# A change to a kernel

A Trainium2 kernel in raw Bass. Each change is traced through the code before it is run; then its result is given, and at the end why.

## The inputs

From the reference program:

~~~python
D_MODEL = 1024
BATCH = 1
SEQ = 512
DEPTH = 1
MIX_WIDTH = D_MODEL
FOURIER_WIDTH = MIX_WIDTH // 2
N_FOURIER_GROUPS = 4
FOURIER_GROUP = FOURIER_WIDTH // N_FOURIER_GROUPS
N_DIFF_HEADS = 4
DIFF_V_DIM = (MIX_WIDTH - FOURIER_WIDTH) // N_DIFF_HEADS
DIFF_QK_DIM = DIFF_V_DIM // 2
Q_WIDTH = N_DIFF_HEADS * 2 * DIFF_QK_DIM
V_WIDTH = N_DIFF_HEADS * DIFF_V_DIM
IN_COLS = FOURIER_WIDTH + 2 * Q_WIDTH + V_WIDTH
Q_BLOCK = 128
N_BUCKETS = 32
MAX_DISTANCE = 128
N_EXPERTS = 32
TOP_K = 4
D_FF = D_MODEL
SWIGLU_ALPHA = 1.702
SWIGLU_LIMIT = 7.0
MOE_BLOCK = 128
EPS = 1e-6
kernel_name = "hybrid_fourier_diffattn_moe_block"
_drawn_inputs = setup_inputs
def setup_inputs(seed: int = 0) -> dict:
    key = jax.random.key(seed)
    ks = jax.random.split(key, 24)
    f32 = jnp.float32
    L, D = DEPTH, D_MODEL
    nrm = lambda k, shape, s: jax.random.normal(k, shape, f32) * s
    return {
        "x": nrm(ks[0], (BATCH, SEQ, D), 1.0),
        "c": nrm(ks[1], (BATCH, D), 1.0),
        "w_ada": nrm(ks[2], (L, D, 6 * D), D ** -0.5),
        "b_ada": nrm(ks[3], (L, 6 * D), 0.1),
        "g_mix": 1.0 + nrm(ks[4], (L, D), 0.05),
        "w_in": nrm(ks[5], (L, D, IN_COLS), D ** -0.5),
        "w_fourier": nrm(ks[6], (L, N_FOURIER_GROUPS, FOURIER_GROUP, FOURIER_GROUP), FOURIER_GROUP ** -0.5),
        "q_norm_g": 1.0 + nrm(ks[7], (L, DIFF_QK_DIM), 0.05),
        "k_norm_g": 1.0 + nrm(ks[8], (L, DIFF_QK_DIM), 0.05),
        "lambda_q1": nrm(ks[9], (L, DIFF_QK_DIM), 0.1),
        "lambda_k1": nrm(ks[10], (L, DIFF_QK_DIM), 0.1),
        "lambda_q2": nrm(ks[11], (L, DIFF_QK_DIM), 0.1),
        "lambda_k2": nrm(ks[12], (L, DIFF_QK_DIM), 0.1),
        "g_subln": 1.0 + nrm(ks[13], (L, DIFF_V_DIM), 0.05),
        "w_out": nrm(ks[14], (L, MIX_WIDTH, D), MIX_WIDTH ** -0.5),
        "rel_bias": nrm(ks[15], (N_BUCKETS, N_DIFF_HEADS), 0.5),
        "g_ffn": 1.0 + nrm(ks[16], (L, D), 0.05),
        "w_router": nrm(ks[17], (L, D, N_EXPERTS), D ** -0.5),
        "b_router": nrm(ks[18], (L, N_EXPERTS), 0.01),
        "w1": nrm(ks[19], (L, N_EXPERTS, D, 2 * D_FF), D ** -0.5),
        "b1": nrm(ks[20], (L, N_EXPERTS, 2 * D_FF), 0.02),
        "w2": nrm(ks[21], (L, N_EXPERTS, D_FF, D), D_FF ** -0.5),
        "b2": nrm(ks[22], (L, N_EXPERTS, D), 0.02),
    }
def setup_inputs(seed=0):
    import zlib
    import numpy as np
    out = dict(_drawn_inputs(seed))
    spreads = {}
    factors = {'q_norm_g': 4.398,
     'k_norm_g': 4.345,
     'lambda_q1': 24.9,
     'lambda_k1': 31.008,
     'lambda_k2': 33.04,
     'b_router': 3.31,
     'b1': 6.949,
     'b2': 8.0,
     'lambda_q2': 8.0}
    for name, (base, spread) in spreads.items():
        noise = np.random.default_rng([zlib.crc32(name.encode()), seed]).standard_normal(out[name].shape)
        drawn = base * np.exp(spread * noise) if base else spread * noise
        out[name] = __import__('jax').numpy.asarray(drawn.astype(out[name].dtype))
    for name, factor in factors.items():
        out[name] = (out[name] * factor).astype(out[name].dtype)
    return out
~~~

## The kernel

This version passes the check below. Parts that the changes do not touch are left out, as marked.

~~~python
import math
import numpy as np
import concourse.bass as bass
from concourse import mybir
from contextlib import ExitStack
F32 = mybir.dt.float32
BF16 = mybir.dt.bfloat16
I32 = mybir.dt.int32
U32 = mybir.dt.uint32
ALU = mybir.AluOpType
ACT = mybir.ActivationFunctionType
AX = mybir.AxisListType
P = 128
D = 1024
S = 512
KD = D // P
NT = S // P
HEADS = 4
GROUPS = 4
DQK = 64
DV = 128
COLS = 2048
NBUCKET = 32
REL = 2 * S - 1
TW = S + (NT - 1) * P
NE = 32
TOPK = 4
SLOTS = 64
HALF = D // 2
MAXBLK = 64
NA = S * TOPK
EPS = 1e-6
LAM_INIT = 0.8 - 0.6 * math.exp(-0.3 * 0)
LIMIT = 7.0
ALPHA = 1.702
C_ID, C_ONE, C_UP, C_BLK = 0, 128, 256, 384
C_IOTA, C_THR, C_UEX, C_UIN, C_BI = 512, 544, 552, 648, 744
C_END = C_BI + MAXBLK + 1
SMALL_RING = 2048
def bass_encoder_block(nc, A, out):
    x_v = A["x"].rearrange("b (t p) d -> p (b t) d", p=P)
# ... lines 42 to 48 left out
    x1_dram = nc.dram_tensor("x1_dram", (S, D), F32).ap()
    h2_dram = nc.dram_tensor("h2_dram", (2 * S, HALF), F32).ap()
    y_dram = nc.dram_tensor("y_dram", (2 * NA, HALF), F32).ap()
    slot_dram = nc.dram_tensor("slot_dram", (SLOTS * MAXBLK, 1), I32).ap()
    bias_dram = nc.dram_tensor("bias_dram", (HEADS, REL + 1), F32).ap()
    skew_dram = nc.dram_tensor("skew_dram", (P, HEADS, REL + 1), F32).ap()
    ctx = ExitStack()
    with ctx:
        def sb(name, shape, dt=F32):
            return ctx.enter_context(nc.sbuf_tensor(name, shape, dt))
        def sem(name):
            return ctx.enter_context(nc.semaphore(name))
        WA = sb("WA", [P, 24576])
        WB = sb("WB", [P, 24576])
        WORK = sb("WORK", [P, 6144])
        cst = sb("cst", [P, C_END])
        cint = sb("cint", [P, 20], I32)
        mod = sb("mod", [P, 48])
        prm = sb("prm", [P, 64])
        vec = sb("vec", [P, 56])
        pcol = sb("pcol", [P, 15])
        brow = sb("brow", [1, NE])
# ... lines 71 to 73 left out
        gate = sb("gate", [P, NT, TOPK])
        gdense = sb("gdense", [P, NT, NE])
        table = sb("table", [1, NE + 1], I32)
        gcur = sb("gcur", [P, 1], I32)
        scur = sb("scur", [P, 1], I32)
        bank = [ctx.enter_context(nc.psum_tensor(f"bank{i}", [P, 512], F32)) for i in range(8)]
        ident = cst[:, C_ID:C_ID + P]
        ones = cst[:, C_ONE:C_ONE + P]
        upper = cst[:, C_UP:C_UP + P]
        blocks64 = cst[:, C_BLK:C_BLK + P]
        def k3(ap, n):
            return ap.rearrange("p (a n) -> p a n", n=n)
# ... lines 86 to 101 left out
        wr = k3(WB[:, 12032:12288], NE)
        xn2 = k3(WB[:, 4096:8192], D)
        mixT = k3(WB[:, 12288:16384], S)
        w_out = k3(WB[:, 16384:24576], D)
        h2T = k3(WB[:, 16384:20480], S)
        ebuf = [k3(b, S) for b in (WORK[:, 0:1024], WORK[:, 1024:2048], WB[:, 23552:24576])]
        aT = WORK[:, 2048:6144].rearrange("p (b k n) -> p b k n", b=2, k=NT)
        wf = WB[:, 13824:14336]
# ... lines 110 to 119 left out
        lgt = k3(WORK[:, rt0:rt0 + 128], NE)
        top = k3(WORK[:, rt0 + 128:rt0 + 160], 8)
        topi = k3(WORK[:, rt0 + 160:rt0 + 192], 8).bitcast(U32)
        topf = k3(WORK[:, rt0 + 192:rt0 + 208], TOPK)
        member = k3(WORK[:, rt0 + 208:rt0 + 336], NE)
        place = k3(WORK[:, rt0 + 336:rt0 + 464], NE)
        dest = WORK[:, rt0 + 464:rt0 + 480]
        desti = WORK[:, rt0 + 480:rt0 + 496].bitcast(I32)
        destr = WORK[:, rt0 + 496:rt0 + 512].bitcast(I32)
        onehot = WORK[:, rt0 + 512:rt0 + 1024].rearrange("p (t k e) -> p t k e", t=NT, k=TOPK)
        picked = WORK[:, rt0 + 1024:rt0 + 1536].rearrange("p (t k e) -> p t k e", t=NT, k=TOPK)
        empty = WORK[:, 1024:1056].bitcast(I32)
        slots = WORK[:, 1056:1056 + MAXBLK].bitcast(I32)
        slotq = WORK[:, 1120:1120 + MAXBLK].bitcast(I32)
        blkt = WORK[0:96, 1184:1184 + MAXBLK + 1]
        cntc = WORK[0:NE, 1250:1251]
        nbt = WORK[0:NE, 1252:1259]
        nbc = WORK[0:NE, 1260:1261]
        nbw = WORK[0:NE, 1264:1264 + P]
        expr = WORK[:, 1392:1424]
# ... lines 140 to 176 left out
        in_small = sem("in_small")
# ... lines 178 to 183 left out
        in_dft = sem("in_dft")
        in_wout = sem("in_wout")
        in_b1 = sem("in_b1")
        in_slots = sem("in_slots")
        in_w = [[sem(f"in_w{b}_{j}") for j in range(8)] for b in range(2)]
        bias_out = sem("bias_out")
        skew_out = sem("skew_out")
        empty_out = sem("empty_out")
        x1_out = sem("x1_out")
        h2_out = sem("h2_out")
        slot_out = sem("slot_out")
        out_done = [sem(f"out_done{i}") for i in range(2)]
        prm_tr = sem("prm_tr")
        bias_mm = sem("bias_mm")
# ... lines 198 to 206 left out
        pv_mm = sem("pv_mm")
        oss_mm = sem("oss_mm")
# ... lines 209 to 211 left out
        out_mm = sem("out_mm")
        h2_tr = sem("h2_tr")
        logit_mm = sem("logit_mm")
        rank_mm = sem("rank_mm")
        first_mm = sem("first_mm")
        x_tr = sem("x_tr")
        up_mm = [sem(f"up_mm{i}") for i in range(2)]
        act_tr = sem("act_tr")
        down_half = sem("down_half")
# ... lines 221 to 224 left out
        v_chain = sem("v_chain")
# ... lines 226 to 240 left out
        x1_ok = sem("x1_ok")
        h2_ok = sem("h2_ok")
        h2T_v = sem("h2T_v")
        lgt_ok = sem("lgt_ok")
        dif_ok = sem("dif_ok")
        member_ok = sem("member_ok")
        nb_ok = sem("nb_ok")
        table_ok = sem("table_ok")
        dest_ok = sem("dest_ok")
        idx_ok = sem("idx_ok")
        glu_ok = sem("glu_ok")
        lin_ok = sem("lin_ok")
        act_ok = sem("act_ok")
# ... lines 254 to 276 left out
        h2T_a = sem("h2T_a")
        gexp_ok = sem("gexp_ok")
        sig_ok = sem("sig_ok")
        xT_ok = sem("xT_ok")
        actT_ok = sem("actT_ok")
        grow_ok = sem("grow_ok")
        p_chain = sem("p_chain")
        empty_ok = sem("empty_ok")
        b1_ok = sem("b1_ok")
        gcur_ok = sem("gcur_ok")
        gfirst_ok = sem("gfirst_ok")
        gathered = sem("gathered")
        scattered = sem("scattered")
# ... lines 290 to 296 left out
        PAIRS = NE // 2
        NSMALL = 6
        @block.sync
        def _(sp):
# ... lines 301 to 303 left out
            def load_ada(pair):
                for i in range(2):
                    sp.dma_start(wada[i], wada_v[:, :, (2 * pair + i) * D:(2 * pair + i + 1) * D]).then_inc(in_ada[i], 16)
# ... lines 307 to 325 left out
            def load_w1(e, b, n):
                sp.dma_start(w1b[b][:, 8 * n:8 * n + 8, :], w1_v[:, e, :, 512 * n:512 * n + 512])\
                    .then_inc(in_w[b][(n % 2) * 2 + n // 2], 16)
            def load_w2(e, b, part, half):
                k0 = half * 4 + part * 2
                sp.dma_start(w2b[b][:, k0:k0 + 2, :], w2_v[:, e, k0:k0 + 2, :])\
                    .then_inc(in_w[b][4 + part * 2 + half], 16)
# ... lines 333 to 337 left out
            sp.wait_ge(row_mm, 3)
            sp.dma_start(wr, wr_v).then_inc(in_wr, 16)
            sp.wait_ge(prob_tr, 16)
            sp.dma_start(w_out[:, KD - 1:KD, :], wout_v[:, KD - 1:KD, :]).then_inc(in_wout, 16)
            sp.wait_ge(pv_mm, HEADS)
            for r in range(3):
                sp.dma_start(b1raw[32 * r:32 * r + 32, :], A["b1"].rearrange("l e n -> (l e) n")).then_inc(in_b1, 16)
            sp.wait_ge(mixo_ok, HEADS)
            for part in range(2):
                for half in range(2):
                    load_w2(0, 0, part, half)
            for t in range(NT):
                sp.wait_ge(x1_ok, t + 1)
                sp.dma_start(x1_dram.rearrange("(t p) d -> p t d", p=P)[:, t, :], x[:, t, :]).then_inc(x1_out, 16)
                sp.wait_ge(h2_ok, t + 1)
                sp.dma_start(h2_dram.rearrange("(t p h) d -> p t (h d)", p=P, h=2)[:, t, :], xn2[:, t, :]).then_inc(h2_out, 16)
            sp.wait_ge(x1_out, 16 * NT)
            sp.wait_ge(h2_out, 16 * NT)
            sp.wait_ge(logit_mm, 1)
            for n in (0, 2, 1, 3):
                load_w1(1, 1, n)
            for part in range(2):
                for half in range(2):
                    load_w2(1, 1, part, half)
            sp.wait_ge(slot_out, 16 * NT * TOPK)
            for half in range(2):
                sp.dma_start(slots[64 * half:64 * half + 64, :], slot_dram.rearrange("(s b) o -> s (b o)", b=MAXBLK))\
                    .then_inc(in_slots, 16)
            sp.wait_ge(table_ok, 1)
            with sp.Fori(1, PAIRS) as i:
                for b in range(2):
                    last = sp.value_load(table[0:1, bass.ds(2 * i - 1 + b, 1)], min_val=1, max_val=MAXBLK)
                    e = 2 * i + b
                    def underway(j):
                        if j >= 3:
                            sp.wait_ge(in_w[b][j - 3], 16 * (i + 1))
                        else:
                            sp.wait_ge(in_w[1 - b][j + 5], 16 * (i + b))
                    sp.wait_ge(table_ok, 1)
                    for j, (used, n) in enumerate(((up_mm[0], 0), (up_mm[0], 2), (up_mm[1], 1), (up_mm[1], 3))):
                        sp.wait_ge(used, last)
# ... lines 379 to 398 left out
        def _(pe):
# ... lines 400 to 482 left out
            def modulation_row(r):
                pe.wait_ge(diag_ok, r + 1)
                if r >= 1:
                    pe.wait_ge(row_ok, r)
                for c in range(2):
                    last = pe.matmul(bank[6 + c][:, :], ones, diag[:, c * 512:(c + 1) * 512], start=True, stop=True)
                last.then_inc(row_mm, 1)
# ... lines 490 to 492 left out
            for n in range(16 + 6):
# ... lines 494 to 516 left out
                if n >= 6 and n % 4 == 2 and n <= 18:
# ... lines 518 to 523 left out
                    for k in range(NT):
                        last = pe.matmul(bank[6][:, :], v[:, k, hh * DV:(hh + 1) * DV],
                                         aT[:, hh % 2, k, :], start=(k == 0), stop=(k == NT - 1))
                    last.then_inc(pv_mm, 1)
            pe.wait_ge(mixo_ok, HEADS)
            pe.wait_ge(in_wout, 32)
            for i in range(8):
                if i >= 4:
                    pe.wait_ge(x1_ok, (i - 4) // 2 + 1)
                for k in range(KD):
                    last = pe.matmul(bank[i % 4][:, :], mixT[:, k, (i // 2) * P:(i // 2 + 1) * P],
                                     w_out[:, k, (i % 2) * 512:(i % 2) * 512 + 512], start=(k == 0), stop=(k == KD - 1))
                last.then_inc(out_mm, 1)
            pe.wait_ge(h2_ok, NT)
            for j in range(KD):
                if j >= 4:
                    pe.wait_ge(h2T_v if j % 2 else h2T_a, (j - 4) // 2 + 1)
                for t in range(NT):
                    last = pe.transpose(bank[j % 4][:, t * P:(t + 1) * P], xn2[:, t, j * P:(j + 1) * P], ident)
                last.then_inc(h2_tr, 1)
            pe.wait_ge(h2T_a, KD // 2)
            pe.wait_ge(h2T_v, KD // 2)
            pe.wait_ge(in_wr, 16)
            for t in range(NT):
                for k in range(KD):
                    pe.matmul(bank[4][:, t * NE:(t + 1) * NE], h2T[:, k, t * P:(t + 1) * P], wr[:, k, :],
                              start=(k == 0), stop=False)
                last = pe.matmul(bank[4][:, t * NE:(t + 1) * NE], ones[0:1, :], brow[0:1, :], start=False, stop=True)
            last.then_inc(logit_mm, 1)
            pe.wait_ge(member_ok, 1)
            for t in range(NT):
                for u in range(t + 1):
                    pe.matmul(bank[5][:, t * NE:(t + 1) * NE], upper if u == t else ones, member[:, u, :],
                              start=(u == 0), stop=(u == t))
            for t in range(NT):
                last = pe.matmul(bank[6][0:NE, 0:1], member[:, t, :], ones[:, 0:1], start=(t == 0), stop=(t == NT - 1))
            last.then_inc(rank_mm, 1)
            pe.wait_ge(nb_ok, 1)
            pe.matmul(bank[7][:, 0:NE + 1], nbw, upper[0:NE, 0:NE + 1], start=True, stop=True)
            pe.matmul(bank[3][0:96, 0:1], cst[0:NE, C_UEX:C_UEX + 96], nbc, start=True, stop=True)
            pe.matmul(bank[3][0:96, 1:2], cst[0:NE, C_UIN:C_UIN + 96], nbc, start=True, stop=True).then_inc(first_mm, 1)
            def turn_rows(b):
                pe.wait_ge(gathered, 16 * (b + 1))
                for c in range(4):
                    last = pe.transpose(bank[2][:, c * P:(c + 1) * P], xg[:, c * P:(c + 1) * P], ident)
                last.then_inc(x_tr, 1)
            def expert_block(b, buf, nth):
# ... lines 571 to 573 left out
                for part in range(2):
                    for half in range(2):
                        pe.wait_ge(ready[2 * part + half], 16 * nth)
                        n = 2 * half + part
                        o = bank[part][64 * half:64 * half + 64, :]
# ... lines 579 to 632 left out
        def output_root(act, h):
            act.wait_ge(oss_mm, h + 1)
            act.activation(qk[:, 4 + h, :], bank[7][:, :], ACT.Sqrt, bias=oeps, scale=1.0 / DV).then_inc(o_root, 1)
        @block.scalar
        def _(act):
# ... lines 638 to 655 left out
            def qk_norm_root(g):
                act.wait_ge(qkss_mm, g + 1)
                if g >= 2:
                    act.wait_ge(qk_ok, g - 1)
                act.activation(ebuf[1][:, g % 2, :], bank[4 + g % 2][:, :], ACT.Ln, bias=epsc, scale=1.0 / DQK)\
                    .then_inc(qk_ln, 1)
                act.wait_ge(qk_ln, g + 1)
                act.activation(ebuf[1][:, g % 2, :], ebuf[1][:, g % 2, :], ACT.Exp, scale=-0.5).then_inc(qk_root, 1)
# ... lines 664 to 692 left out
            for n in range(16 + 6):
# ... lines 694 to 709 left out
                if 2 <= n <= 17:
# ... lines 711 to 713 left out
                    if h >= 2:
                        act.wait_ge(pv_mm, h - 1)
                    act.activation(aT[:, h % 2, :, qt * P:(qt + 1) * P],
                                   bank[4 + i % 2][:, :].rearrange("p (k q) -> p k q", k=NT), ACT.Copy)\
# ... lines 718 to 720 left out
            for t in range(NT):
                act.wait_ge(x1_ok, t + 1)
                act.activation(xn2[:, t, :], x[:, t, :], ACT.Square, accum_out=ssq2[:, t:t + 1]).then_inc(sq2_ok, 1)
                act.wait_ge(sq2_ok, t + 1)
                act.activation(rstd2[:, t:t + 1], ssq2[:, t:t + 1], ACT.Sqrt, bias=epsc, scale=1.0 / D)\
                    .then_inc(root2_ok, 1)
            for j in range(0, KD, 2):
                act.wait_ge(h2_tr, j + 1)
                act.activation(h2T[:, j, :], bank[j % 4][:, :], ACT.Copy).then_inc(h2T_a, 1)
            act.wait_ge(dif_ok, 1)
            act.activation(gate[:, :, :], gate[:, :, :], ACT.Exp).then_inc(gexp_ok, 1)
            def copy_rows():
                act.activation(WORK[:, 512:1024], bank[2][:, :], ACT.Copy).then_inc(xT_ok, 1)
            act.wait_ge(x_tr, 1)
            copy_rows()
            act.wait_ge(table_ok, 1)
            total = act.value_load(table[0:1, NE:NE + 1], min_val=NE, max_val=MAXBLK)
            with act.Fori(0, total) as b:
# ... lines 739 to 752 left out
        def _(dve):
            count = [0]
            def link(ins):
                count[0] += 1
                ins.then_inc(v_chain, 1)
                dve.wait_ge(v_chain, count[0])
# ... lines 759 to 810 left out
            def qk_norm(g):
                dve.wait_ge(qk_root, g + 1)
                r = ebuf[1][:, g % 2, :]
                dve.scalar_tensor_tensor(out=qk[:, g, :], in0=qk[:, g, :], scalar=qg[:, g // 4:g // 4 + 1], in1=r,
                                         op0=ALU.mult, op1=ALU.mult).then_inc(qk_ok, 1)
# ... lines 816 to 828 left out
            def output_norm(h):
                dve.wait_ge(o_root, h + 1)
                link(dve.reciprocal(qk[:, 4 + h, :], qk[:, 4 + h, :]))
                dve.scalar_tensor_tensor(out=mixT[:, 4 + h, :], in0=bank[6][:, :], scalar=gsub, in1=qk[:, 4 + h, :],
                                         op0=ALU.mult, op1=ALU.mult).then_inc(mixo_ok, 1)
# ... lines 834 to 858 left out
            dve.wait_ge(row_ok, 3)
            def residual(t):
                for c in range(2):
                    i = 2 * t + c
                    cs = slice(c * 512, (c + 1) * 512)
                    dve.wait_ge(out_mm, i + 1)
                    link(dve.tensor_tensor(xn2[:, t, cs], bank[i % 4][:, :], gate_row[:, cs], ALU.mult))
                dve.tensor_tensor(x[:, t, :], x[:, t, :], xn2[:, t, :], ALU.add).then_inc(x1_ok, 1)
            def modulate(t):
                dve.wait_ge(root2_ok, t + 1)
                link(dve.reciprocal(rstd2[:, t:t + 1], rstd2[:, t:t + 1]))
                link(dve.scalar_tensor_tensor(out=xn2[:, t, :], in0=x[:, t, :], scalar=rstd2[:, t:t + 1], in1=scale_row,
                                              op0=ALU.mult, op1=ALU.mult))
                dve.tensor_tensor(xn2[:, t, :], xn2[:, t, :], shift_row, ALU.add).then_inc(h2_ok, 1)
            for t in range(NT + 1):
                if t < NT:
                    residual(t)
                if t:
                    modulate(t - 1)
            for j in range(1, KD, 2):
                dve.wait_ge(h2_tr, j + 1)
                dve.tensor_copy(h2T[:, j, :], bank[j % 4][:, :]).then_inc(h2T_v, 1)
            dve.wait_ge(b1_ok, 1)
            dve.wait_ge(logit_mm, 1)
            link(dve.tensor_copy(lgt.rearrange("p t e -> p (t e)"), bank[4][:, 0:NT * NE]))
            for t in range(NT):
                link(dve.max(top[:, t, :], lgt[:, t, :]))
                link(dve.max_index(topi[:, t, :], top[:, t, :], lgt[:, t, :]))
            dve.tensor_tensor(gate[:, :, :], top[:, :, 0:TOPK], top[:, :, 0:1].to_broadcast([P, NT, TOPK]), ALU.subtract)\
                .then_inc(dif_ok, 1)
            link(dve.tensor_copy(topf, topi[:, :, 0:TOPK]))
            for t in range(NT):
                for k in range(TOPK):
                    last = dve.tensor_scalar(onehot[:, t, k, :], cst[:, C_IOTA:C_IOTA + NE], topf[:, t, k:k + 1], None,
                                             ALU.is_equal)
            link(last)
            dve.tensor_reduce(member, onehot.rearrange("p t k e -> p t e k"), axis=AX.X, op=ALU.add).then_inc(member_ok, 1)
            dve.wait_ge(gexp_ok, 1)
            link(dve.tensor_reduce(dest[:, 0:NT], gate[:, :, :], axis=AX.X, op=ALU.add))
            link(dve.reciprocal(dest[:, 0:NT], dest[:, 0:NT]))
# ... lines 899 to 902 left out
                                         .to_broadcast([P, TOPK, NE]), ALU.mult)
            link(last)
            link(dve.tensor_reduce(gdense[:, :, :], picked.rearrange("p t k e -> p t e k"), axis=AX.X, op=ALU.add))
            dve.wait_ge(rank_mm, 1)
            link(dve.tensor_copy(cntc, bank[6][0:NE, 0:1]))
            link(dve.tensor_scalar(nbt, cst[0:NE, C_THR:C_THR + 7], cntc, None, ALU.is_lt))
            link(dve.tensor_reduce(nbc, nbt, axis=AX.X, op=ALU.add))
            link(dve.tensor_scalar_add(nbc, nbc, 1.0))
            dve.tensor_scalar(nbw, ones[0:NE, :], nbc, None, ALU.mult).then_inc(nb_ok, 1)
            dve.wait_ge(first_mm, 1)
            link(dve.tensor_scalar(expr, bank[7][:, 0:NE], float(SLOTS), None, ALU.mult))
            dve.tensor_copy(table[0:1, :], bank[7][0:1, 0:NE + 1]).then_inc(table_ok, 1)
            link(dve.tensor_copy(lims, bank[3][0:96, 0:2]))
            bi = cst[0:96, C_BI:C_BI + MAXBLK + 1]
            link(dve.tensor_scalar(blkt, bi, lims[:, 0:1], None, ALU.is_ge))
            link(dve.scalar_tensor_tensor(out=own[:, :], in0=bi, scalar=lims[:, 1:2], in1=blkt, op0=ALU.is_lt, op1=ALU.mult))
            link(dve.tensor_tensor(place, bank[5][:, 0:NT * NE].rearrange("p (t e) -> p t e", e=NE),
                                   expr.rearrange("p (o e) -> p o e", o=1).to_broadcast([P, NT, NE]), ALU.add))
            for t in range(NT):
                last = dve.tensor_tensor(picked[:, t], onehot[:, t], place[:, t, :].rearrange("p (o e) -> p o e", o=1)
                                         .to_broadcast([P, TOPK, NE]), ALU.mult)
            link(last)
            link(dve.tensor_reduce(dest.rearrange("p (t k) -> p t k", k=TOPK), picked, axis=AX.X, op=ALU.add))
            link(dve.tensor_copy(desti, dest))
            def whole(i, n):
                return cint[:, i:i + 1].to_broadcast([P, n])
            link(dve.tensor_tensor(destr, desti, whole(17, NT * TOPK), ALU.bitwise_and))
            link(dve.tensor_scalar(destr, destr, MAXBLK, None, ALU.mult))
            link(dve.tensor_tensor(desti, desti, whole(18, NT * TOPK), ALU.logical_shift_right))
            dve.tensor_tensor(destr, destr, desti, ALU.add).then_inc(dest_ok, 1)
            dve.wait_ge(in_slots, 32)
            link(dve.tensor_tensor(slotq, slots, whole(19, MAXBLK), ALU.logical_shift_right))
            link(dve.tensor_scalar(slotq, slotq, S - 1, 2, ALU.min, ALU.mult))
            link(dve.memset(gidx[:, MAXBLK:MAXBLK + 1], 0))
            link(dve.memset(sidx[:, MAXBLK:MAXBLK + 1], 0))
            hc = whole(16, MAXBLK)
            link(dve.tensor_tensor(gidx[:, 0:MAXBLK], slotq, hc, ALU.add))
            link(dve.tensor_scalar(slots, slots, 2, None, ALU.mult))
            dve.tensor_tensor(sidx[:, 0:MAXBLK], slots, hc, ALU.add).then_inc(idx_ok, 1)
            dve.wait_ge(idx_ok, 1)
            total = dve.value_load(table[0:1, NE:NE + 1], min_val=NE, max_val=MAXBLK)
            with dve.Fori(0, total) as b:
                for part in range(2):
                    c = slice(256 * part, 256 * part + 256)
                    z = bank[part][:, :].rearrange("p (f two) -> p f two", two=2)
                    dve.wait_ge(up_mm[part], b + 1)
                    dve.tensor_scalar(glu[:, c], z[:, :, 0], LIMIT, None, ALU.min).then_inc(glu_ok, 1)
                    dve.tensor_scalar(lin[:, c], z[:, :, 1], LIMIT, -LIMIT, ALU.min, ALU.max).then_inc(lin_ok, 1)
                    dve.wait_ge(lin_ok, 4 * b + 1 + 2 * part)
                    dve.wait_ge(glu_ok, 2 * b + 1 + part)
# ... lines 953 to 984 left out
        def _(pool):
            count = [0]
            def link(ins):
                count[0] += 1
                ins.then_inc(p_chain, 1)
                pool.wait_ge(p_chain, count[0])
# ... lines 991 to 995 left out
                for j in range(KD):
                    last = pool.tensor_scalar(diag[:, j * P:(j + 1) * P], ident, cols[:, j:j + 1], None, ALU.mult)
                last.then_inc(diag_ok, 1)
            pool.wait_ge(pv_mm, HEADS)
            pool.wait_ge(oss_mm, HEADS)
            pool.memset(empty, NA).then_inc(empty_ok, 1)
            pool.wait_ge(empty_ok, 1)
            pool.dma_start(slot_dram.rearrange("(p n) o -> p (n o)", p=P), empty).then_inc(empty_out, 16)
            pool.wait_ge(empty_out, 16)
            pool.wait_ge(in_b1, 48)
            link(pool.tensor_copy(b1s, b1raw))
            link(pool.tensor_tensor(b1raw, b1raw, b1s, ALU.subtract))
            for r in range(1, 3):
                for q in range(r, 3):
                    rows = slice(32 * q, 32 * q + 32)
                    link(pool.tensor_copy(b1s[rows, :], b1raw[rows, :]))
                    if q > r:
                        link(pool.tensor_tensor(b1raw[rows, :], b1raw[rows, :], b1s[rows, :], ALU.subtract))
            pool.memset(scur[:, :], 0).then_inc(b1_ok, 1)
            pool.wait_ge(dest_ok, 1)
            pool.wait_ge(in_small, 16 * NSMALL)
            for i in range(NT * TOPK):
                pool.indirect_dma_start(slot_dram, bass.IndirectOffsetOnAxis(ap=destr[:, i:i + 1], axis=0),
                                        cint[:, i:i + 1], None).then_inc(slot_out, 16)
            def gather():
                pool.indirect_dma_start(xg, None, h2_dram, bass.IndirectOffsetOnAxis(ap=gcur[:, 0:1], axis=0),
                                        bounds_check=2 * S - 1, oob_is_err=False)\
                    .then_inc(gathered, 16)
            def choose(b):
                pool.tensor_copy(pick[:, :], own[:, bass.ds(b, 1)].to_broadcast([96, SLOTS])).then_inc(pick_ok, 1)
            def settled(since=idx_ok, value=1):
                pool.wait_ge(since, value)
            pool.wait_ge(idx_ok, 1)
            pool.wait_ge(h2_out, 16 * NT)
            pool.tensor_copy(gcur[:, :], gidx[:, 0:1]).then_inc(gfirst_ok, 1)
            pool.tensor_copy(scur[:, :], sidx[:, 0:1]).then_inc(ysb_free, 1)
            choose(0)
            pool.wait_ge(gfirst_ok, 1)
# ... lines 1034 to 1058 left out
_INS = ["x", "c", "w_ada", "b_ada", "g_mix", "w_in", "w_fourier", "q_norm_g", "k_norm_g", "lambda_q1", "lambda_k1",
        "lambda_q2", "lambda_k2", "g_subln", "w_out", "rel_bias", "g_ffn", "w_router", "b_router", "w1", "b1", "w2", "b2"]
_PACKED = ["c", "g_mix", "g_ffn", "b_ada", "q_norm_g", "k_norm_g", "g_subln", "lambda_q1", "lambda_k1", "lambda_q2",
           "lambda_k2"]
def tables():
    f = np.float32
    const = np.zeros((P, C_END), f)
# ... lines 1066 to 1072 left out
    const[0:NE, C_UEX:C_UEX + 96] = np.tile(e[:, None] < e[None, :], (1, 3))
    const[0:NE, C_UIN:C_UIN + 96] = np.tile(e[:, None] <= e[None, :], (1, 3))
    const[:, C_BI:C_BI + MAXBLK + 1] = np.arange(MAXBLK + 1)
    ci = np.zeros((P, 20), np.int32)
    p = np.arange(P)
    for t in range(NT):
        for k in range(TOPK):
            ci[:, t * TOPK + k] = (t * P + p) * TOPK + k
    ci[:, 16:20] = np.stack([p // SLOTS, np.full(P, SLOTS - 1), np.full(P, 6), np.full(P, 2)], 1)
    c = np.arange(DV)
    ang = 2 * np.pi * (np.outer(c, c) % DV) / DV
    chan = np.concatenate([np.cos(ang), np.sin(ang)], 1).astype(f)
# ... lines 1085 to 1098 left out
def kernel(**inputs):
# ... lines 1100 to 1115 left out
    A = {n: nc.dram_tensor(n, a.shape, mybir.dt.from_np(a.dtype), kind="ExternalInput").ap() for n, a in arrays.items()}
    out = nc.dram_tensor("out", (1, S, D), F32, kind="ExternalOutput").ap()
# ... lines 1118 to 1121 left out
~~~

## The check

Each version is built for the chip and then run in the instruction-level simulator with its race detector on. The run must end, and the outputs must be finite and agree with the reference within bounds. A version can fail by a data race, a semaphore race, a deadlock, NaN or inf, wrong values, a read of memory that it has not written, or a refusal by the build. The simulator fills memory that was never written with NaN and refuses most reads of bytes that still belong to an earlier tile.

## Change 1, to the kernel above

~~~diff
--- before.py
+++ after.py
@@ -35,7 +35,8 @@
 ALPHA = 1.702
 C_ID, C_ONE, C_UP, C_BLK = 0, 128, 256, 384
 C_IOTA, C_THR, C_UEX, C_UIN, C_BI = 512, 544, 552, 648, 744
-C_END = C_BI + MAXBLK + 1
+C_ASG = C_BI + MAXBLK + 1
+C_END = C_ASG + NT * TOPK
 SMALL_RING = 2048
 def bass_encoder_block(nc, A, out):
     x_v = A["x"].rearrange("b (t p) d -> p (b t) d", p=P)
@@ -49,7 +50,6 @@
     x1_dram = nc.dram_tensor("x1_dram", (S, D), F32).ap()
     h2_dram = nc.dram_tensor("h2_dram", (2 * S, HALF), F32).ap()
     y_dram = nc.dram_tensor("y_dram", (2 * NA, HALF), F32).ap()
-    slot_dram = nc.dram_tensor("slot_dram", (SLOTS * MAXBLK, 1), I32).ap()
     bias_dram = nc.dram_tensor("bias_dram", (HEADS, REL + 1), F32).ap()
     skew_dram = nc.dram_tensor("skew_dram", (P, HEADS, REL + 1), F32).ap()
     ctx = ExitStack()
@@ -62,7 +62,7 @@
         WB = sb("WB", [P, 24576])
         WORK = sb("WORK", [P, 6144])
         cst = sb("cst", [P, C_END])
-        cint = sb("cint", [P, 20], I32)
+        cint = sb("cint", [P, 4], I32)
         mod = sb("mod", [P, 48])
         prm = sb("prm", [P, 64])
         vec = sb("vec", [P, 56])
@@ -103,7 +103,7 @@
         xn2 = k3(WB[:, 4096:8192], D)
         mixT = k3(WB[:, 12288:16384], S)
         w_out = k3(WB[:, 16384:24576], D)
-        h2T = k3(WB[:, 16384:20480], S)
+        h2T = mixT
         ebuf = [k3(b, S) for b in (WORK[:, 0:1024], WORK[:, 1024:2048], WB[:, 23552:24576])]
         aT = WORK[:, 2048:6144].rearrange("p (b k n) -> p b k n", b=2, k=NT)
         wf = WB[:, 13824:14336]
@@ -128,7 +128,10 @@
         destr = WORK[:, rt0 + 496:rt0 + 512].bitcast(I32)
         onehot = WORK[:, rt0 + 512:rt0 + 1024].rearrange("p (t k e) -> p t k e", t=NT, k=TOPK)
         picked = WORK[:, rt0 + 1024:rt0 + 1536].rearrange("p (t k e) -> p t k e", t=NT, k=TOPK)
-        empty = WORK[:, 1024:1056].bitcast(I32)
+        dests = WORK[:, 1024:1024 + NT * TOPK]
+        destb = WORK[:, 1040:1040 + NT * TOPK]
+        slothot = k3(WORK[:, 1536:3584], P)
+        blkhot = k3(WORK[:, 0:NT * TOPK * MAXBLK], MAXBLK)
         slots = WORK[:, 1056:1056 + MAXBLK].bitcast(I32)
         slotq = WORK[:, 1120:1120 + MAXBLK].bitcast(I32)
         blkt = WORK[0:96, 1184:1184 + MAXBLK + 1]
@@ -184,14 +187,11 @@
         in_dft = sem("in_dft")
         in_wout = sem("in_wout")
         in_b1 = sem("in_b1")
-        in_slots = sem("in_slots")
         in_w = [[sem(f"in_w{b}_{j}") for j in range(8)] for b in range(2)]
         bias_out = sem("bias_out")
         skew_out = sem("skew_out")
-        empty_out = sem("empty_out")
         x1_out = sem("x1_out")
         h2_out = sem("h2_out")
-        slot_out = sem("slot_out")
         out_done = [sem(f"out_done{i}") for i in range(2)]
         prm_tr = sem("prm_tr")
         bias_mm = sem("bias_mm")
@@ -212,8 +212,10 @@
         out_mm = sem("out_mm")
         h2_tr = sem("h2_tr")
         logit_mm = sem("logit_mm")
+        count_mm = sem("count_mm")
         rank_mm = sem("rank_mm")
         first_mm = sem("first_mm")
+        slot_mm = sem("slot_mm")
         x_tr = sem("x_tr")
         up_mm = [sem(f"up_mm{i}") for i in range(2)]
         act_tr = sem("act_tr")
@@ -247,6 +249,7 @@
         nb_ok = sem("nb_ok")
         table_ok = sem("table_ok")
         dest_ok = sem("dest_ok")
+        slothot_ok = sem("slothot_ok")
         idx_ok = sem("idx_ok")
         glu_ok = sem("glu_ok")
         lin_ok = sem("lin_ok")
@@ -281,8 +284,8 @@
         actT_ok = sem("actT_ok")
         grow_ok = sem("grow_ok")
         p_chain = sem("p_chain")
-        empty_ok = sem("empty_ok")
         b1_ok = sem("b1_ok")
+        blkhot_ok = sem("blkhot_ok")
         gcur_ok = sem("gcur_ok")
         gfirst_ok = sem("gfirst_ok")
         gathered = sem("gathered")
@@ -349,20 +352,18 @@
             for t in range(NT):
                 sp.wait_ge(x1_ok, t + 1)
                 sp.dma_start(x1_dram.rearrange("(t p) d -> p t d", p=P)[:, t, :], x[:, t, :]).then_inc(x1_out, 16)
+                if t == NT - 1:
+                    sp.wait_ge(out_mm, 2 * NT)
+                    for part in range(2):
+                        for half in range(2):
+                            load_w2(1, 1, part, half)
                 sp.wait_ge(h2_ok, t + 1)
                 sp.dma_start(h2_dram.rearrange("(t p h) d -> p t (h d)", p=P, h=2)[:, t, :], xn2[:, t, :]).then_inc(h2_out, 16)
             sp.wait_ge(x1_out, 16 * NT)
             sp.wait_ge(h2_out, 16 * NT)
-            sp.wait_ge(logit_mm, 1)
+            sp.wait_ge(logit_mm, NT)
             for n in (0, 2, 1, 3):
                 load_w1(1, 1, n)
-            for part in range(2):
-                for half in range(2):
-                    load_w2(1, 1, part, half)
-            sp.wait_ge(slot_out, 16 * NT * TOPK)
-            for half in range(2):
-                sp.dma_start(slots[64 * half:64 * half + 64, :], slot_dram.rearrange("(s b) o -> s (b o)", b=MAXBLK))\
-                    .then_inc(in_slots, 16)
             sp.wait_ge(table_ok, 1)
             with sp.Fori(1, PAIRS) as i:
                 for b in range(2):
@@ -526,42 +527,62 @@
                                          aT[:, hh % 2, k, :], start=(k == 0), stop=(k == NT - 1))
                     last.then_inc(pv_mm, 1)
             pe.wait_ge(mixo_ok, HEADS)
+            def turn_h2(t):
+                pe.wait_ge(h2_ok, t + 1)
+                if t:
+                    pe.wait_ge(h2T_a, t)
+                    pe.wait_ge(h2T_v, t)
+                for k in range(KD):
+                    last = pe.transpose(bank[4 + k // 4][:, (k % 4) * P:(k % 4 + 1) * P], xn2[:, t, k * P:(k + 1) * P], ident)
+                last.then_inc(h2_tr, 1)
+            def router(t):
+                pe.wait_ge(h2T_a, t + 1)
+                pe.wait_ge(h2T_v, t + 1)
+                if t >= 2:
+                    pe.wait_ge(member_ok, t - 1)
+                for k in range(KD):
+                    pe.matmul(bank[7 - t % 2][:, 0:NE], h2T[:, k, t * P:(t + 1) * P], wr[:, k, :],
+                              start=(k == 0), stop=False)
+                pe.matmul(bank[7 - t % 2][:, 0:NE], ones[0:1, :], brow[0:1, :], start=False, stop=True)\
+                    .then_inc(logit_mm, 1)
             pe.wait_ge(in_wout, 32)
-            for i in range(8):
-                if i >= 4:
-                    pe.wait_ge(x1_ok, (i - 4) // 2 + 1)
-                for k in range(KD):
-                    last = pe.matmul(bank[i % 4][:, :], mixT[:, k, (i // 2) * P:(i // 2 + 1) * P],
-                                     w_out[:, k, (i % 2) * 512:(i % 2) * 512 + 512], start=(k == 0), stop=(k == KD - 1))
-                last.then_inc(out_mm, 1)
-            pe.wait_ge(h2_ok, NT)
-            for j in range(KD):
-                if j >= 4:
-                    pe.wait_ge(h2T_v if j % 2 else h2T_a, (j - 4) // 2 + 1)
-                for t in range(NT):
-                    last = pe.transpose(bank[j % 4][:, t * P:(t + 1) * P], xn2[:, t, j * P:(j + 1) * P], ident)
-                last.then_inc(h2_tr, 1)
-            pe.wait_ge(h2T_a, KD // 2)
-            pe.wait_ge(h2T_v, KD // 2)
             pe.wait_ge(in_wr, 16)
             for t in range(NT):
-                for k in range(KD):
-                    pe.matmul(bank[4][:, t * NE:(t + 1) * NE], h2T[:, k, t * P:(t + 1) * P], wr[:, k, :],
-                              start=(k == 0), stop=False)
-                last = pe.matmul(bank[4][:, t * NE:(t + 1) * NE], ones[0:1, :], brow[0:1, :], start=False, stop=True)
-            last.then_inc(logit_mm, 1)
-            pe.wait_ge(member_ok, 1)
-            for t in range(NT):
+                for c in range(2):
+                    i = 2 * t + c
+                    if i >= 4:
+                        pe.wait_ge(x1_ok, t - 1)
+                    for k in range(KD):
+                        last = pe.matmul(bank[i % 4][:, :], mixT[:, k, t * P:(t + 1) * P],
+                                         w_out[:, k, c * 512:c * 512 + 512], start=(k == 0), stop=(k == KD - 1))
+                    last.then_inc(out_mm, 1)
+                    if c == 0 and t >= 2:
+                        router(t - 2)
+                if t >= 1:
+                    turn_h2(t - 1)
+            router(NT - 2)
+            turn_h2(NT - 1)
+            router(NT - 1)
+            for t in range(NT):
+                pe.wait_ge(member_ok, t + 1)
+                if t == NT - 1:
+                    for u in range(NT):
+                        last = pe.matmul(bank[5][0:NE, 0:1], member[:, u, :], ones[:, 0:1], start=(u == 0), stop=(u == NT - 1))
+                    last.then_inc(count_mm, 1)
                 for u in range(t + 1):
-                    pe.matmul(bank[5][:, t * NE:(t + 1) * NE], upper if u == t else ones, member[:, u, :],
-                              start=(u == 0), stop=(u == t))
-            for t in range(NT):
-                last = pe.matmul(bank[6][0:NE, 0:1], member[:, t, :], ones[:, 0:1], start=(t == 0), stop=(t == NT - 1))
+                    last = pe.matmul(bank[0][:, t * NE:(t + 1) * NE], upper if u == t else ones, member[:, u, :],
+                                     start=(u == 0), stop=(u == t))
             last.then_inc(rank_mm, 1)
             pe.wait_ge(nb_ok, 1)
-            pe.matmul(bank[7][:, 0:NE + 1], nbw, upper[0:NE, 0:NE + 1], start=True, stop=True)
+            pe.matmul(bank[4][:, 0:NE + 1], nbw, upper[0:NE, 0:NE + 1], start=True, stop=True)
             pe.matmul(bank[3][0:96, 0:1], cst[0:NE, C_UEX:C_UEX + 96], nbc, start=True, stop=True)
             pe.matmul(bank[3][0:96, 1:2], cst[0:NE, C_UIN:C_UIN + 96], nbc, start=True, stop=True).then_inc(first_mm, 1)
+            for j in range(NT * TOPK):
+                pe.wait_ge(slothot_ok, j + 1)
+                pe.wait_ge(blkhot_ok, j + 1)
+                last = pe.matmul(bank[5][:, 0:MAXBLK], slothot[:, j, :], blkhot[:, j, :], start=(j == 0),
+                                 stop=(j == NT * TOPK - 1))
+            last.then_inc(slot_mm, 1)
             def turn_rows(b):
                 pe.wait_ge(gathered, 16 * (b + 1))
                 for c in range(4):
@@ -724,9 +745,9 @@
                 act.wait_ge(sq2_ok, t + 1)
                 act.activation(rstd2[:, t:t + 1], ssq2[:, t:t + 1], ACT.Sqrt, bias=epsc, scale=1.0 / D)\
                     .then_inc(root2_ok, 1)
-            for j in range(0, KD, 2):
-                act.wait_ge(h2_tr, j + 1)
-                act.activation(h2T[:, j, :], bank[j % 4][:, :], ACT.Copy).then_inc(h2T_a, 1)
+                for u in ([t - 1] if 0 < t < NT - 1 else [t - 1, t] if t else []):
+                    act.wait_ge(h2_tr, u + 1)
+                    act.activation(h2T[:, 0:4, u * P:(u + 1) * P], k3(bank[4][:, :], P), ACT.Copy).then_inc(h2T_a, 1)
             act.wait_ge(dif_ok, 1)
             act.activation(gate[:, :, :], gate[:, :, :], ACT.Exp).then_inc(gexp_ok, 1)
             def copy_rows():
@@ -870,53 +891,50 @@
                 link(dve.scalar_tensor_tensor(out=xn2[:, t, :], in0=x[:, t, :], scalar=rstd2[:, t:t + 1], in1=scale_row,
                                               op0=ALU.mult, op1=ALU.mult))
                 dve.tensor_tensor(xn2[:, t, :], xn2[:, t, :], shift_row, ALU.add).then_inc(h2_ok, 1)
-            for t in range(NT + 1):
-                if t < NT:
-                    residual(t)
-                if t:
-                    modulate(t - 1)
-            for j in range(1, KD, 2):
-                dve.wait_ge(h2_tr, j + 1)
-                dve.tensor_copy(h2T[:, j, :], bank[j % 4][:, :]).then_inc(h2T_v, 1)
-            dve.wait_ge(b1_ok, 1)
-            dve.wait_ge(logit_mm, 1)
-            link(dve.tensor_copy(lgt.rearrange("p t e -> p (t e)"), bank[4][:, 0:NT * NE]))
-            for t in range(NT):
+            def copy_h2T(t):
+                dve.wait_ge(h2_tr, t + 1)
+                dve.tensor_copy(h2T[:, 4:8, t * P:(t + 1) * P], k3(bank[5][:, :], P)).then_inc(h2T_v, 1)
+            def choose(t):
+                dve.wait_ge(logit_mm, t + 1)
+                link(dve.tensor_copy(lgt[:, t, :], bank[7 - t % 2][:, 0:NE]))
                 link(dve.max(top[:, t, :], lgt[:, t, :]))
                 link(dve.max_index(topi[:, t, :], top[:, t, :], lgt[:, t, :]))
-            dve.tensor_tensor(gate[:, :, :], top[:, :, 0:TOPK], top[:, :, 0:1].to_broadcast([P, NT, TOPK]), ALU.subtract)\
-                .then_inc(dif_ok, 1)
-            link(dve.tensor_copy(topf, topi[:, :, 0:TOPK]))
-            for t in range(NT):
+                link(dve.tensor_copy(topf[:, t, :], topi[:, t, 0:TOPK]))
                 for k in range(TOPK):
                     last = dve.tensor_scalar(onehot[:, t, k, :], cst[:, C_IOTA:C_IOTA + NE], topf[:, t, k:k + 1], None,
                                              ALU.is_equal)
-            link(last)
-            dve.tensor_reduce(member, onehot.rearrange("p t k e -> p t e k"), axis=AX.X, op=ALU.add).then_inc(member_ok, 1)
-            dve.wait_ge(gexp_ok, 1)
-            link(dve.tensor_reduce(dest[:, 0:NT], gate[:, :, :], axis=AX.X, op=ALU.add))
-            link(dve.reciprocal(dest[:, 0:NT], dest[:, 0:NT]))
-            link(dve.tensor_tensor(gate[:, :, :], gate[:, :, :],
-                                   dest[:, 0:NT].rearrange("p (t o) -> p t o", o=1).to_broadcast([P, NT, TOPK]), ALU.mult))
-            for t in range(NT):
-                last = dve.tensor_tensor(picked[:, t], onehot[:, t], gate[:, t, :].rearrange("p (k o) -> p k o", o=1)
-                                         .to_broadcast([P, TOPK, NE]), ALU.mult)
-            link(last)
-            link(dve.tensor_reduce(gdense[:, :, :], picked.rearrange("p t k e -> p t e k"), axis=AX.X, op=ALU.add))
-            dve.wait_ge(rank_mm, 1)
-            link(dve.tensor_copy(cntc, bank[6][0:NE, 0:1]))
+                link(last)
+                dve.tensor_reduce(member[:, t, :], onehot[:, t].rearrange("p k e -> p e k"), axis=AX.X, op=ALU.add)\
+                    .then_inc(member_ok, 1)
+            for t in range(NT):
+                residual(t)
+                if t >= 1:
+                    copy_h2T(t - 1)
+                modulate(t)
+                if t == 2:
+                    dve.wait_ge(b1_ok, 1)
+                if t >= 2:
+                    choose(t - 2)
+            copy_h2T(NT - 1)
+            choose(NT - 2)
+            choose(NT - 1)
+            dve.tensor_tensor(gate[:, :, :], top[:, :, 0:TOPK], top[:, :, 0:1].to_broadcast([P, NT, TOPK]), ALU.subtract)\
+                .then_inc(dif_ok, 1)
+            dve.wait_ge(count_mm, 1)
+            link(dve.tensor_copy(cntc, bank[5][0:NE, 0:1]))
             link(dve.tensor_scalar(nbt, cst[0:NE, C_THR:C_THR + 7], cntc, None, ALU.is_lt))
             link(dve.tensor_reduce(nbc, nbt, axis=AX.X, op=ALU.add))
             link(dve.tensor_scalar_add(nbc, nbc, 1.0))
             dve.tensor_scalar(nbw, ones[0:NE, :], nbc, None, ALU.mult).then_inc(nb_ok, 1)
             dve.wait_ge(first_mm, 1)
-            link(dve.tensor_scalar(expr, bank[7][:, 0:NE], float(SLOTS), None, ALU.mult))
-            dve.tensor_copy(table[0:1, :], bank[7][0:1, 0:NE + 1]).then_inc(table_ok, 1)
+            link(dve.tensor_scalar(expr, bank[4][:, 0:NE], float(SLOTS), None, ALU.mult))
+            dve.tensor_copy(table[0:1, :], bank[4][0:1, 0:NE + 1]).then_inc(table_ok, 1)
             link(dve.tensor_copy(lims, bank[3][0:96, 0:2]))
             bi = cst[0:96, C_BI:C_BI + MAXBLK + 1]
             link(dve.tensor_scalar(blkt, bi, lims[:, 0:1], None, ALU.is_ge))
             link(dve.scalar_tensor_tensor(out=own[:, :], in0=bi, scalar=lims[:, 1:2], in1=blkt, op0=ALU.is_lt, op1=ALU.mult))
-            link(dve.tensor_tensor(place, bank[5][:, 0:NT * NE].rearrange("p (t e) -> p t e", e=NE),
+            dve.wait_ge(rank_mm, 1)
+            link(dve.tensor_tensor(place, bank[0][:, 0:NT * NE].rearrange("p (t e) -> p t e", e=NE),
                                    expr.rearrange("p (o e) -> p o e", o=1).to_broadcast([P, NT, NE]), ALU.add))
             for t in range(NT):
                 last = dve.tensor_tensor(picked[:, t], onehot[:, t], place[:, t, :].rearrange("p (o e) -> p o e", o=1)
@@ -926,19 +944,35 @@
             link(dve.tensor_copy(desti, dest))
             def whole(i, n):
                 return cint[:, i:i + 1].to_broadcast([P, n])
-            link(dve.tensor_tensor(destr, desti, whole(17, NT * TOPK), ALU.bitwise_and))
-            link(dve.tensor_scalar(destr, destr, MAXBLK, None, ALU.mult))
-            link(dve.tensor_tensor(desti, desti, whole(18, NT * TOPK), ALU.logical_shift_right))
-            dve.tensor_tensor(destr, destr, desti, ALU.add).then_inc(dest_ok, 1)
-            dve.wait_ge(in_slots, 32)
-            link(dve.tensor_tensor(slotq, slots, whole(19, MAXBLK), ALU.logical_shift_right))
-            link(dve.tensor_scalar(slotq, slotq, S - 1, 2, ALU.min, ALU.mult))
+            link(dve.tensor_tensor(destr, desti, whole(1, NT * TOPK), ALU.bitwise_and))
+            link(dve.tensor_tensor(desti, desti, whole(2, NT * TOPK), ALU.logical_shift_right))
+            dve.tensor_copy(destb, desti)
+            dve.tensor_copy(dests, destr).then_inc(dest_ok, 1)
+            dve.wait_ge(dest_ok, 1)
+            count64 = cst[:, C_BI:C_BI + SLOTS].rearrange("p (o s) -> p o s", o=1).to_broadcast([P, 2, SLOTS])
+            for j in range(NT * TOPK):
+                dve.tensor_scalar(slothot[:, j, :].rearrange("p (h s) -> p h s", h=2), count64, dests[:, j:j + 1], None, ALU.is_equal)\
+                    .then_inc(slothot_ok, 1)
             link(dve.memset(gidx[:, MAXBLK:MAXBLK + 1], 0))
             link(dve.memset(sidx[:, MAXBLK:MAXBLK + 1], 0))
-            hc = whole(16, MAXBLK)
+            dve.wait_ge(slot_mm, 1)
+            link(dve.tensor_scalar_add(slots, bank[5][:, 0:MAXBLK], float(NA)))
+            link(dve.tensor_tensor(slotq, slots, whole(3, MAXBLK), ALU.logical_shift_right))
+            link(dve.tensor_scalar(slotq, slotq, S - 1, 2, ALU.min, ALU.mult))
+            hc = whole(0, MAXBLK)
             link(dve.tensor_tensor(gidx[:, 0:MAXBLK], slotq, hc, ALU.add))
             link(dve.tensor_scalar(slots, slots, 2, None, ALU.mult))
             dve.tensor_tensor(sidx[:, 0:MAXBLK], slots, hc, ALU.add).then_inc(idx_ok, 1)
+            dve.wait_ge(gexp_ok, 1)
+            link(dve.tensor_reduce(dest[:, 0:NT], gate[:, :, :], axis=AX.X, op=ALU.add))
+            link(dve.reciprocal(dest[:, 0:NT], dest[:, 0:NT]))
+            link(dve.tensor_tensor(gate[:, :, :], gate[:, :, :],
+                                   dest[:, 0:NT].rearrange("p (t o) -> p t o", o=1).to_broadcast([P, NT, TOPK]), ALU.mult))
+            for t in range(NT):
+                last = dve.tensor_tensor(picked[:, t], onehot[:, t], gate[:, t, :].rearrange("p (k o) -> p k o", o=1)
+                                         .to_broadcast([P, TOPK, NE]), ALU.mult)
+            link(last)
+            link(dve.tensor_reduce(gdense[:, :, :], picked.rearrange("p t k e -> p t e k"), axis=AX.X, op=ALU.add))
             dve.wait_ge(idx_ok, 1)
             total = dve.value_load(table[0:1, NE:NE + 1], min_val=NE, max_val=MAXBLK)
             with dve.Fori(0, total) as b:
@@ -996,12 +1030,6 @@
                 for j in range(KD):
                     last = pool.tensor_scalar(diag[:, j * P:(j + 1) * P], ident, cols[:, j:j + 1], None, ALU.mult)
                 last.then_inc(diag_ok, 1)
-            pool.wait_ge(pv_mm, HEADS)
-            pool.wait_ge(oss_mm, HEADS)
-            pool.memset(empty, NA).then_inc(empty_ok, 1)
-            pool.wait_ge(empty_ok, 1)
-            pool.dma_start(slot_dram.rearrange("(p n) o -> p (n o)", p=P), empty).then_inc(empty_out, 16)
-            pool.wait_ge(empty_out, 16)
             pool.wait_ge(in_b1, 48)
             link(pool.tensor_copy(b1s, b1raw))
             link(pool.tensor_tensor(b1raw, b1raw, b1s, ALU.subtract))
@@ -1013,10 +1041,9 @@
                         link(pool.tensor_tensor(b1raw[rows, :], b1raw[rows, :], b1s[rows, :], ALU.subtract))
             pool.memset(scur[:, :], 0).then_inc(b1_ok, 1)
             pool.wait_ge(dest_ok, 1)
-            pool.wait_ge(in_small, 16 * NSMALL)
-            for i in range(NT * TOPK):
-                pool.indirect_dma_start(slot_dram, bass.IndirectOffsetOnAxis(ap=destr[:, i:i + 1], axis=0),
-                                        cint[:, i:i + 1], None).then_inc(slot_out, 16)
+            for j in range(NT * TOPK):
+                pool.tensor_scalar(blkhot[:, j, :], cst[:, C_BI:C_BI + MAXBLK], destb[:, j:j + 1],
+                                   cst[:, C_ASG + j:C_ASG + j + 1], ALU.is_equal, ALU.mult).then_inc(blkhot_ok, 1)
             def gather():
                 pool.indirect_dma_start(xg, None, h2_dram, bass.IndirectOffsetOnAxis(ap=gcur[:, 0:1], axis=0),
                                         bounds_check=2 * S - 1, oob_is_err=False)\
@@ -1073,12 +1100,11 @@
     const[0:NE, C_UEX:C_UEX + 96] = np.tile(e[:, None] < e[None, :], (1, 3))
     const[0:NE, C_UIN:C_UIN + 96] = np.tile(e[:, None] <= e[None, :], (1, 3))
     const[:, C_BI:C_BI + MAXBLK + 1] = np.arange(MAXBLK + 1)
-    ci = np.zeros((P, 20), np.int32)
     p = np.arange(P)
     for t in range(NT):
         for k in range(TOPK):
-            ci[:, t * TOPK + k] = (t * P + p) * TOPK + k
-    ci[:, 16:20] = np.stack([p // SLOTS, np.full(P, SLOTS - 1), np.full(P, 6), np.full(P, 2)], 1)
+            const[:, C_ASG + t * TOPK + k] = (t * P + p) * TOPK + k - NA
+    ci = np.stack([p // SLOTS, np.full(P, SLOTS - 1), np.full(P, 6), np.full(P, 2)], 1).astype(np.int32)
     c = np.arange(DV)
     ang = 2 * np.pi * (np.outer(c, c) % DV) / DV
     chan = np.concatenate([np.cos(ang), np.sin(ang)], 1).astype(f)
~~~

### Trace

**Step 1. Hunks, in order.**
- Constants: `C_ASG` = 809, `C_END` = 825 (was 809).
- `slot_dram` goes. `cint` shrinks from 20 to 4 columns.
- `h2T = mixT`, WB[12288:16384] instead of WB[16384:20480].
- WORK: `empty` goes. New are `dests` 1024:1040, `destb` 1040:1056, `slothot` 1536:3584, `blkhot` 0:1024.
- Semaphores: `in_slots`, `empty_out`, `slot_out`, `empty_ok` go. `count_mm`, `slot_mm`, `slothot_ok`, `blkhot_ok` are new.
- SP: `load_w2(1,1)` moves up behind `out_mm` 8. `load_w1(1,1)` waits `logit_mm` 4. The slot reload goes.
- PE: projection, transposes (banks 4, 5) and router (banks 7, 6) interleave per tile. Count goes to bank 5, ranks to bank 0, block starts to bank 4, slot matmuls to bank 5.
- ACT: copies of h2T chunks 0:4 move inside the tile loop.
- DVE: per-tile copies and `choose`, one-hot slots, gate normalising moved after `idx_ok`.
- `blkhot` is built.
- Tables: assignment numbers minus NA in cst. `ci` is [128,4].

**Step 2. Space.** Per partition, WA and WB take 196608 bytes and WORK 24576. Before, cst was 809·4 = 3236 and cint 80, 3316 together. After, they are 825·4 = 3300 and 16, again 3316. Rounded to 32 bytes it is 3264+96 = 3360 against 3328+32 = 3360. The total is unchanged.

**Step 3. Can the interleaved order deadlock?**
- PE t=0: outputs 0, 1. t=1: outputs 2, 3, then `turn_h2(0)` waits `h2_ok` 1. DVE gives it after `residual(0)` and `root2_ok` 1. ACT needs only `x1_ok` 1.
- DVE t=1: `residual(1)` needs `out_mm` 4 (issued before `turn_h2(0)`), then `copy_h2T(0)` needs `h2_tr` 1. ACT t=1 computes root 2, then copies u=0.
- PE t=2: output 4 waits `x1_ok` 1. `router(0)` needs `h2T_a` 1 and `h2T_v` 1, both reachable. Output 5, then `turn_h2(1)` with `h2_ok` 2, which needs `root2_ok` 2, already reached.
- DVE t=2: `residual(2)` needs `out_mm` 6, `copy_h2T(1)` needs `h2_tr` 2, `modulate(2)` needs root 3, `choose(0)` needs `logit_mm` 1.
- PE t=3: output 6 waits `x1_ok` 2, `router(1)` needs copies 2, output 7, `turn_h2(2)` needs `h2_ok` 3.
- DVE t=3: `residual(3)` needs `out_mm` 8. ACT t=3 performs its root first, then u=2 and u=3, so `modulate(3)` gets root 4. `choose(1)` needs logit 2.
- Tail: `router(2)` needs copies 3 and `member_ok` 1. `turn_h2(3)` needs `h2_ok` 4. ACT u=3 and DVE `copy_h2T(3)` follow. `router(3)` needs `member_ok` 2. Every wait has an earlier producer. `b1_ok` depends on Pool and the b1 DMAs, neither of which needs this chain.

**Step 4. Does h2T overwrite live mixT?** Copies for u write columns u·128 to u·128+127 after `h2_tr` u+1. PE issued every output matmul of tile u before that transpose, and the tensor page says matmuls complete in program order. Later outputs read higher columns only. `wr` ends at 12288, where h2T begins.

**Step 5. Are the PSUM banks free when rewritten?**
- Output banks: i=4 waits `x1_ok` 1, after DVE read banks 0, 1. i=6 waits 2, after banks 2, 3.
- Banks 4, 5: `turn_h2(t)` waits both copy counts at t.
- Bank 7 at `router(0)`: `h2T_v` 1 follows DVE's `row_ok` 3 wait and `mixo_ok` 4 covers the norm. `router(2)` waits `member_ok` 1, after the bank 7 copy. `router(3)` likewise for bank 6.
- Bank 5 for the count: `member_ok` 4 follows `copy_h2T(3)`. Bank 0 for ranks: its last reader is `residual(2)`, before `choose(0)`. Bank 4 for block starts: PE had `h2T_a` 4.
- Slot matmuls into bank 5 follow `nb_ok`, after DVE read the count. DVE reads count in bank 5 while PE writes bank 0, so no collision of the kind the Trainium skill's PSUM page describes.
- Accumulation groups within bank 0 run one after another, so a later `start` harms no open group. The j=0 slot matmul clears and j=15 closes, with nothing else in bank 5 between.

**Step 6. Is the early weight load safe?** `load_w2(1,1)` waits `out_mm` 8, so all `w_out` reads are finished. The exact `w2b` slice is not printed; eight 1024-wide rows fit WB[16384:24576] beside 32 rows of 512 for `w1b`. h2T no longer lives there. `load_w1(1,1)` comes after `x1_out`, `h2_out` and `logit_mm` 4, which ends the reads of x, xn2, `wr` and h2T. Its `in_w` counts remain one each.

**Step 7. Pool's removed waits.** Does b1 work now reach bytes that `oss_mm` protected? The b1raw DMAs wait `pv_mm` 4 and Pool waits `in_b1` 48, so `pv_mm` is carried over. `b1s` is not printed. The fixed buffers leave at most about 1 KiB outside WA, WB and WORK, so it lies most likely in the aT part of WORK, freed by `pv_mm`. The `oss_mm` wait fits the deleted `empty` in ebuf[1]. Pool's read of cst without `in_small` is ordered by `dest_ok`, since DVE has used cst before it.

**Step 8. The slot arithmetic.** dest = 64·block + slot. `destr` = dest & 63, `desti` = dest >> 6, matching masks 63 and 6 in the new columns 1 and 2. The matmul gives, at row m and column b, the sum of (slot == m mod 64)·(block == b)·(a − 2048). Each place has at most one assignment, so the entry is a − 2048 or 0. Adding 2048 gives a, or 2048 when empty, as `empty` held NA. All are small integers. Last case: 2048 >> 2 = 512, min 511, times 2 = 1022, plus half 0 or 1: in bounds. Two [P,1] fp32 scalars in Pool's `tensor_scalar` share a dtype, all operands in SBUF; `slots` is int32 written to SBUF from one PSUM input.

**Step 9. Unlinked copies.** `destb` has no increment of its own, and `dest_ok` sits on the next DVE instruction. The vector page has each op start after the previous pipe drains, and the PSUM page calls the queue strict FIFO; `link(last)` in the onehot loop relies on the same completion. Pool waits `dest_ok` before `destb`. `dests` is waited on before the slothot loop, and PE waits both per-j counts, 1 to 16.

**Step 10. New overlaps in WORK.** `slothot` 1536:3584 and the routing scratch at `rt0`: does slothot hit `onehot`, read later by the gates? `rt0` is not printed. Beyond 3584 there are 2560 floats, exactly 1536 for the scratch plus 1024 for a bf16 `b1s`, which fits a disjoint layout. `blkhot` ends at 1024, `dests` starts there. The reuse of WORK[512:1024] by `copy_rows` follows `gathered`, `idx_ok` and `slot_mm`.

**Step 11. Gates after `idx_ok`.** `gdense` is finished before DVE enters its loop. `dest` and `picked` were consumed before. Its consumers are in omitted lines; anything after the first block's DVE signals is ordered. Pool and PE may start block 0 meanwhile, but their printed writes miss the rt0 scratch unless `xg` or `pick`, both unprinted, lies there.

**Step 12. Weighing.** No printed line yields a fault. The riskiest new access is the write of h2T into mixT during the projection, closed by the transpose following tile u's matmuls and by `act.wait_ge(h2_tr, u + 1)` and its DVE twin. Residual risk is in unseen addresses for `rt0`, `b1s`, `xg`, `pick` and readers of `gdense`. The forecast is that it will pass.

Verdict before the run: it passes the check (chance of passing: 83 in 100).

### Result

The version passed the check.

## Why change 1 passed

A near version failed with a data race:

~~~text
PsumBankConflict: PSUM bank conflict (core 0): DVE READ(bank7) and the earlier PE WRITE(bank7) both use PSUM bank 7, partitions 0-31, and nothing orders them: the earlier instruction is PE instruction #539 and engine DVE is only synchronized with PE instructions through #525.
Prior Instruction I-987 :  PE Matmult out=[dt.float32@bank7_set+32:[[512, 128], [1, 32]]] in=[dt.float32@WB_set+12192:[[24576, 128], [1, 32]], dt.float32@WB_set+14976:[[24576, 128], [1, 128]]] start_tensor_calc=False stop_tensor_calc=False tile_size=(128, 128) tile_position=(0, 0) 
[cut]
~~~

From that version to this one:

~~~diff
--- before.py
+++ after.py
@@ -539,8 +539,10 @@
                 pe.wait_ge(h2T_a, t + 1)
                 pe.wait_ge(h2T_v, t + 1)
+                if t >= 2:
+                    pe.wait_ge(member_ok, t - 1)
                 for k in range(KD):
-                    pe.matmul(bank[7][:, t * NE:(t + 1) * NE], h2T[:, k, t * P:(t + 1) * P], wr[:, k, :],
+                    pe.matmul(bank[7 - t % 2][:, 0:NE], h2T[:, k, t * P:(t + 1) * P], wr[:, k, :],
                               start=(k == 0), stop=False)
-                pe.matmul(bank[7][:, t * NE:(t + 1) * NE], ones[0:1, :], brow[0:1, :], start=False, stop=True)\
+                pe.matmul(bank[7 - t % 2][:, 0:NE], ones[0:1, :], brow[0:1, :], start=False, stop=True)\
                     .then_inc(logit_mm, 1)
             pe.wait_ge(in_wout, 32)
@@ -569,5 +571,5 @@
                     last.then_inc(count_mm, 1)
                 for u in range(t + 1):
-                    last = pe.matmul(bank[6][:, t * NE:(t + 1) * NE], upper if u == t else ones, member[:, u, :],
+                    last = pe.matmul(bank[0][:, t * NE:(t + 1) * NE], upper if u == t else ones, member[:, u, :],
                                      start=(u == 0), stop=(u == t))
             last.then_inc(rank_mm, 1)
@@ -895,5 +897,5 @@
             def choose(t):
                 dve.wait_ge(logit_mm, t + 1)
-                link(dve.tensor_copy(lgt[:, t, :], bank[7][:, t * NE:(t + 1) * NE]))
+                link(dve.tensor_copy(lgt[:, t, :], bank[7 - t % 2][:, 0:NE]))
                 link(dve.max(top[:, t, :], lgt[:, t, :]))
                 link(dve.max_index(topi[:, t, :], top[:, t, :], lgt[:, t, :]))
@@ -933,5 +935,5 @@
             link(dve.scalar_tensor_tensor(out=own[:, :], in0=bi, scalar=lims[:, 1:2], in1=blkt, op0=ALU.is_lt, op1=ALU.mult))
             dve.wait_ge(rank_mm, 1)
-            link(dve.tensor_tensor(place, bank[6][:, 0:NT * NE].rearrange("p (t e) -> p t e", e=NE),
+            link(dve.tensor_tensor(place, bank[0][:, 0:NT * NE].rearrange("p (t e) -> p t e", e=NE),
                                    expr.rearrange("p (o e) -> p o e", o=1).to_broadcast([P, NT, NE]), ALU.add))
             for t in range(NT):
~~~

The weak place is the router logits, which PE now writes per tile while DVE reads an earlier tile. `router(1)` waits `h2T_v` 2, which `copy_h2T(1)` gives before DVE reaches `choose(0)`, so that wait leaves the two concurrent.

In the near version both used `bank[7]` at different columns. The message's PE write starts at bank7+32. Its operands, WB+12192 = 12032+5·32 and WB+14976 = 12288+5·512+128, make it `router(1)` at k=5. The DVE read is not named beyond bank 7; it is likely the `lgt` copy in `choose(0)`.

`bank[7 - t % 2]` sends tile 1 to bank 6. When tile 2 returns to bank 7, `pe.wait_ge(member_ok, t - 1)` waits for count 1, which follows the linked copy in `choose(0)`. Tile 3 waits for count 2 in the same way.

Bank 6 now holds logits, and the rank matmuls start after `router(3)`, which waits for `member_ok` 2, while `choose(3)` may still read it. They therefore moved to bank 0, last read by `residual(2)`, before `choose(0)`.

The message's first sentence names the bank and partitions 0-31 and no columns, and the diff shows that the columns of the two tiles were disjoint. The Trainium skill's page "PSUM — Partial Sum Buffer" agrees, per bank and quadrant.

The trace in hindsight. The forecast was right. Step 5 decided it: it closed the bank 7 and bank 6 reuse with `member_ok` 1 and 2, and bank 0 by its last reader.

Step 9 is false in "has each op start after the previous pipe drains". The vector page adds that an op that is not held starts earlier, and that the DRAIN is not a data-visibility fence. The run ordered `destb` well enough for the simulator; that says nothing of the chip.

Recounts hold: 3360 bytes before and after, the waits of step 3, and 1022 plus 0 or 1 in step 8.

Steps 6, 7, 10 and 11 rested partly on unprinted addresses (`w2b`, `b1s`, `rt0`, `xg`, `pick`) or unseen readers of `gdense`. The pass settles those doubts for the simulator only.

To carry over. When matmuls and their PSUM readers are pipelined per tile, check each write against readers of the whole bank, not of its columns, and find the count that proves the earlier tile's read finished before the bank is reused.
